# A change to a kernel

A Trainium2 kernel in Tile. Each change is traced through the code before it is run; then its result is given, and at the end why.

## The inputs

From the reference program:

~~~python
D_MODEL = 1024
BATCH = 1
SEQ = 2048
DEPTH = 2
DEC_BATCH = 1
DEC_SEQ = 64
PAST_LEN = 256
CHUNK = 64
HEAD_DIM = 64
N_HEADS_A = 16
N_KV_A = 2
WINDOW_A = 128
PAST_CHUNKS_A = WINDOW_A // CHUNK
N_HEADS_B = 16
PAST_CHUNKS_B = 8
REL_CLIP_B = 128
T5_BUCKETS = 32
T5_MAX_DIST = 128
WIDTH_A = N_HEADS_A * HEAD_DIM
WIDTH_B = N_HEADS_B * HEAD_DIM
IN_A = 2 * WIDTH_A + 2 * N_KV_A * HEAD_DIM
IN_B = 2 * WIDTH_B + 2 * N_HEADS_B * HEAD_DIM
EPS = 1e-6
NEG_INF = -1e30
kernel_name = 'hybrid_streaming_swa_sink_chunkband_step'
_drawn_inputs = setup_inputs
def setup_inputs(seed: int = 0) -> dict:
    key = jax.random.key(seed)
    ks = jax.random.split(key, 20)
    f32 = jnp.float32
    la = min(WINDOW_A, PAST_LEN)
    lb = min(PAST_CHUNKS_B * CHUNK, PAST_LEN)
    nrm = lambda k, shape, s=1.0: (jax.random.normal(k, shape, f32) * s).astype(f32)
    return {
        'x_prompt': nrm(ks[0], (BATCH, SEQ, D_MODEL)),
        'x_sample': nrm(ks[1], (DEC_BATCH, DEC_SEQ, D_MODEL)),
        'cache_k_a': nrm(ks[2], (DEC_BATCH, la, N_KV_A, HEAD_DIM)),
        'cache_v_a': nrm(ks[3], (DEC_BATCH, la, N_KV_A, HEAD_DIM)),
        'cache_k_b': nrm(ks[4], (DEC_BATCH, lb, N_HEADS_B, HEAD_DIM)),
        'cache_v_b': nrm(ks[5], (DEC_BATCH, lb, N_HEADS_B, HEAD_DIM)),
        't5_table': nrm(ks[6], (T5_BUCKETS, N_HEADS_A), 0.3),
        'norm_a': 1.0 + nrm(ks[7], (D_MODEL,), 0.02),
        'w_in_a': nrm(ks[8], (D_MODEL, IN_A), D_MODEL ** -0.5),
        'q_norm_a': 1.0 + nrm(ks[9], (HEAD_DIM,), 0.02),
        'k_norm_a': 1.0 + nrm(ks[10], (HEAD_DIM,), 0.02),
        'sinks_a': nrm(ks[11], (N_HEADS_A,), 0.5),
        'w_out_a': nrm(ks[12], (WIDTH_A, D_MODEL), WIDTH_A ** -0.5),
        'norm_b': 1.0 + nrm(ks[13], (D_MODEL,), 0.02),
        'w_in_b': nrm(ks[14], (D_MODEL, IN_B), D_MODEL ** -0.5),
        'q_norm_b': 1.0 + nrm(ks[15], (HEAD_DIM,), 0.02),
        'k_norm_b': 1.0 + nrm(ks[16], (HEAD_DIM,), 0.02),
        'rel_bias_b': nrm(ks[17], (N_HEADS_B, 2 * REL_CLIP_B + 1), 0.3),
        'w_out_b': nrm(ks[18], (WIDTH_B, D_MODEL), WIDTH_B ** -0.5),
    }
def setup_inputs(seed=0):
    import zlib
    import numpy as np
    out = dict(_drawn_inputs(seed))
    spreads = {}
    factors = {'t5_table': 2.804,
     'norm_a': 2.834,
     'q_norm_a': 8.0,
     'sinks_a': 64.0,
     'norm_b': 2.726,
     'q_norm_b': 8.0,
     'rel_bias_b': 4.377}
    for name, (base, spread) in spreads.items():
        noise = np.random.default_rng([zlib.crc32(name.encode()), seed]).standard_normal(out[name].shape)
        drawn = base * np.exp(spread * noise) if base else spread * noise
        out[name] = __import__('jax').numpy.asarray(drawn.astype(out[name].dtype))
    for name, factor in factors.items():
        out[name] = (out[name] * factor).astype(out[name].dtype)
    return out
~~~

## The kernel

This version passes the check below. Parts that the changes do not touch are left out, as marked.

~~~python
import math
from contextlib import ExitStack
import concourse.bass as bass
import concourse.tile as tile
from concourse import mybir
from concourse.masks import make_identity
from concourse._compat import with_exitstack
F32 = mybir.dt.float32
F32R = mybir.dt.float32r
AF = mybir.ActivationFunctionType
ALU = mybir.AluOpType
AX = mybir.AxisListType
P = 128
D = 1024
KC = 8
SEQ = 2048
TS = 64
TOK = SEQ + TS
UT = 256
NU = SEQ // UT
NT = SEQ // P
NO = 8
OT = TOK // NO
HD = 64
CA = 128
CB = 256
EPS = 1e-6
BIG = 1e30
VL = 383
WB = 3
XB = 3
# ... lines 32 to 65 left out
):
    nc = tc.nc
    cp = ctx.enter_context(tc.tile_pool(name="cp", bufs=1))
    sb = ctx.enter_context(tc.tile_pool(name="sb", bufs=2))
# ... lines 70 to 72 left out
    def const(shape, name, dt=F32):
        return cp.tile(shape, dt, tag=name, name=name)
    def t(tag, shape, bufs=2, dt=F32):
        uid[0] += 1
        return sb.tile(shape, dt, tag=tag, name=f"{tag}_{uid[0]}", bufs=bufs)
    def psum(tag, cols, bufs, pool=None):
# ... lines 79 to 82 left out
    load = nc.sync.dma_start
    store = nc.sync.dma_start
# ... lines 85 to 88 left out
    mhalf = const([P, 4], "mhalf")
    nc.vector.memset(mhalf, -0.5)
    gain = const([P, 2, KC], "gain")
# ... lines 92 to 94 left out
    qsc = const([P, 2], "qsc")
# ... lines 96 to 98 left out
    kgr = const([P, 2, 2 * HD], "kgr")
# ... lines 100 to 106 left out
    def bias_vectors_a():
        oh = t("res", [P, 2 * OT], 2)
# ... lines 109 to 125 left out
    def bias_tile(layer, head, corner):
        b = t("bias", [P, 256], 6)
        src = vec[layer, head, 0, 127:128]
        load(b, bass.AP(tensor=src.tensor, offset=src.offset, ap=[[VL - 1, P], [1, 256]]))
# ... lines 130 to 133 left out
    def copy_caches():
        store(ka_s[0:64, :], ck_a_rows[0][64:128, :])
        store(va_s[0:64, :], ck_a_rows[1][64:128, :])
        store(kb_s[0:192, :], ck_b_rows[0][64:256, :])
        store(vb_s[0:192, :], ck_b_rows[1][64:256, :])
    units = [(u, UT, [(2 * u, 0, P), (2 * u + 1, P, P)]) for u in range(NU)]
# ... lines 140 to 199 stand in the diff
            nc.tensor.matmul(ps[:, 2 * i : 2 * i + 2], part[:, i * P : (i + 1) * P], ones, start=True, stop=True)
        v = t("ms", [P, 4])
        w = len(tiles)
        nc.vector.tensor_scalar(
            v[:, : 2 * w], ps[:, : 2 * w], 1.0 / D, EPS, op0=ALU.mult, op1=ALU.add
        )
        tt = tiles[0][0]
        nc.gpsimd.tensor_tensor(
            rr[layer][:, tt : tt + w],
            v[:, : 2 * w].rearrange("p (i e) -> p i e", e=2)[:, :, 0],
            mhalf[:, :w],
            op=ALU.pow,
        )
    def project(tile_, xc, w, C, res):
# ... lines 214 to 221 stand in the diff
                nc.tensor.matmul(ps[:n, :C], xh[:, k % 2, :n], wl, start=False, stop=False)
                if k > 0:
                    nc.tensor.matmul(ps[:, :C], xh[:, k % 2, :], wh, start=False, stop=k == KC - 1)
                cost = 2 * C / 2400
            else:
                xh, xl = (a[:, k % 2, t0 : t0 + n] for a in (xh, xl))
                nc.tensor.matmul(ps[:n, :C], xh, wh, start=k == 0, stop=False)
                nc.tensor.matmul(ps[:n, :C], xh, wl, start=False, stop=False)
                nc.tensor.matmul(ps[:n, :C], xl, wh, start=False, stop=k == KC - 1)
                cost = 3 * C / 2400
            if k < KC - 1:
# ... lines 233 to 235 left out
    def scaled(layer, tt, n, dst, ps):
# ... lines 237 to 239 left out
        else:
            nc.scalar.activation(dst[:n], ps[n:], AF.Identity, scale=sc[n:])
            nc.vector.scalar_tensor_tensor(dst[:n], ps[:n], sc[:n], dst[:n], op0=ALU.mult, op1=ALU.add)
    def evacuate(layer, tt, n, ps, C, G, b=None):
        a = t("pa", [P, 384], 4)
        scaled(layer, tt, n, a[:, : C - G], ps[:, : C - G])
        if not G:
            return a
        if b is not None:
            scaled(layer, tt, n, b[:, :G], ps[:, C - G : C])
            return a
        b = t("pb", [P, 256], 5)
        scaled(layer, tt, n, b[:, :G], ps[:, C - G : C])
# ... lines 253 to 284 stand in the diff
    KSA = const([P, CB + TS], "KSA", F32R)
    KSB = const([P, CB + TS], "KSB", F32R)
# ... lines 287 to 299 stand in the diff
        if both:
            split_to(KSA[0:64, 0:C], KSA[64:128, 0:C], raw[0:64, :C])
            split_to(KSB[64:128, 0:C], KSB[0:64, 0:C], raw[64:128, :C])
        else:
            r2 = t("bias", [P, 256], 6)
            load(r2[0:64, :C], ktsrc[64:128, :])
            split_to(KSA[0:64, 0:C], KSA[64:128, 0:C], raw[0:64, :C])
            split_to(KSB[0:64, 0:C], KSB[64:128, 0:C], r2[0:64, :C])
        rv = t("bias", [P, 256], 6)
        rvv = rv[:, : C].rearrange("p (c h d) -> p c h d", h=2, d=HD)
        load(rvv, vsrc)
        nt = C // P
        for c in range(nt):
            split_to(VS[:, c, :, 0:HD], VS[:, c, :, HD:P], rvv[:, c])
    def transpose(out, in_):
# ... lines 315 to 325 stand in the diff
            self.jobs.append(j)
        def step(self):
            if self.gen is None:
                self.n += 1
                if self.n >= len(self.jobs):
                    return False
                if self.n == 0:
                    self.jobs[0].prefetch()
                    self.jobs[0].weights()
                if self.n + 1 < len(self.jobs):
                    nxt = self.jobs[self.n + 1]
                    nxt.prefetch()
                    if nxt.weights is not None:
                        nxt.weights()
                self.gen = self.jobs[self.n].gen()
            c = next(self.gen, None)
            if c is None:
# ... lines 343 to 348 stand in the diff
                pass
    filler = Filler()
    finished = {}
    def layer_a():
        items = []
        st = Item()
        st.w, st.x, st.bias = {}, {}, {}
        def add_unit(qd, unit):
            u, T, tiles = unit
# ... lines 358 to 375 stand in the diff
                    if qd == 0:
# ... lines 377 to 397 stand in the diff
                    if qd == 1 and u == 0 and t0 == 0:
                        bias_vectors_b()
                        copy_caches()
                    yield c
            for it in mine:
                filler.total += 8 * (2 if it.tile[2] < P else 3) * (512 if qd else 768) / 2400
                it.mark = filler.total
            filler.add(prefetch, weights if u == 0 else None, gen)
        for qd in range(4):
            for unit in units[:-2] + [units[-1], units[-2]]:
                add_unit(qd, unit)
        def keys(it, tp):
            tt, t0, n = it.tile
            gk = ksc[:, 0:1]
            if it.unit[0] == NU:
                kd = [a[:, CA : CA + TS] for a in (KSA, KSB)]
            else:
                kd = [a[:, tt * P : (tt + 1) * P] for a in (KA, KB)]
            for kk, rows in zip(kd, halves):
                nc.scalar.activation(kk[0:64], tp[rows], AF.Identity, scale=gk[rows])
            for kk, rows in zip(kd, halves):
                nc.vector.scalar_tensor_tensor(
                    kk[64:128], tp[rows], gk[rows], kk[0:64].bitcast(F32),
# ... lines 421 to 426 stand in the diff
                transpose(tp[:, 2 * n : 3 * n], it.kv[:n, 0:128])
            for j in range(2):
                transpose(tp[:, j * n : (j + 1) * n], it.pr[:n, j * P : (j + 1) * P])
            if it.qd == 0:
                keys(it, tp[:, 2 * n : 3 * n])
            it.q1 = q1 = t("q1", [P, 4, P], 2, F32R)
            it.q2 = q2 = t("q2", [64, 4, P], 2, F32R)
            d1 = [q1.rearrange("p (j e) s -> p j e s", e=2)[:, :, hh, :n] for hh in range(2)]
            d2 = [q2.rearrange("p (j e) s -> p j e s", e=2)[:, :, hh, :n] for hh in range(2)]
# ... lines 436 to 448 stand in the diff
            if qd not in st.bias:
                st.bias[qd] = [bias_tile(0, 4 * qd + h, True) for h in range(4)]
                if qd == 0:
                    load_cache(ckt_a, cv_a, CA, False)
            bias = st.bias[qd]
            kv = qd // 2
            K = (KA, KB)[kv]
            if u == NU:
                K = (KSA, KSB)[kv]
                k0, nk, b0 = 0, CA + TS, 0
                it.vts = [(VS[:, 0, kv], P), (VS[:TS, 1, kv], TS)]
            elif tt == 0:
                k0, nk, b0 = 0, P, P
                it.vts = [(VT[:, 0, kv], P)]
            else:
                k0, nk, b0 = (tt - 1) * P, 2 * P, 0
# ... lines 465 to 467 left out
            for h in range(4):
# ... lines 469 to 471 left out
                nc.tensor.matmul(Sv[h][:n, :nk], it.q1[:, h, :n], keys_, start=True, stop=False)
                nc.tensor.matmul(Sv[h][:n, :nk], it.q2[:, h, :n], keys_[0:64], start=False, stop=True)
            it.nm = nm = t("nm", [P, 4], 3)
            it.sm = sm = t("sm", [P, 4], 3)
            it.pe = []
            for j in range(2):
                p = t("p", [P, 640], 4)
# ... lines 479 to 494 stand in the diff
            nc.gpsimd.tensor_tensor(sm[:n], sm[:n], es[:n], op=ALU.add)
            nc.vector.reciprocal(sm[:n], sm[:n])
            it.G = G = t("G", [P, 256])
            nc.gpsimd.tensor_tensor(
                G[:n].rearrange("p (h d) -> p h d", d=HD),
                it.gate[:n].rearrange("p (h d) -> p h d", d=HD),
                sm[:n].unsqueeze(2).to_broadcast([n, 4, HD]),
                op=ALU.mult,
            )
        def values(it):
            qd = it.qd
# ... lines 506 to 508 left out
            hi, lo = [], []
            for c, (vt, kn) in enumerate(it.vts):
                PT = psum_a("sa", 512, 4)
                for h in range(4):
# ... lines 513 to 519 stand in the diff
                transpose(GT[:, j * n : (j + 1) * n], it.G[:n, j * P : (j + 1) * P])
            it.gt = gate_t(GT[:, : 2 * n].rearrange("p (j s) -> p j s", j=2), n)
        def outputs(it):
            qd = it.qd
            tt, t0, n = it.tile
            hi, lo = it.hi, it.lo
            O = psum("o", 512, 1)
            m = len(it.vts)
            for c, (vt, kn) in enumerate(it.vts):
                nc.tensor.matmul(O[:, : 4 * n], vt, hi[c], start=c == 0, stop=False)
                nc.tensor.matmul(O[:, : 4 * n], vt, lo[c], start=False, stop=c == m - 1)
            finish_pairs(
# ... lines 532 to 534 left out
                og[0][:, 2 * qd : 2 * qd + 2, tt * P : tt * P + n],
            )
            key = 0, it.unit[0]
            finished[key] = finished.get(key, 0) + 1
        def pipeline():
            N = len(items)
            for i in range(-3, N + 1):
                c0 = filler.done
# ... lines 543 to 553 stand in the diff
                filler.to(c0 + 0.95 * (end - c0))
                if 0 <= i - 1:
                    outputs(items[i - 1])
                filler.to(end)
                assert i + 3 >= N or items[i + 3].ready
        return pipeline
    def gate_t(GT, n):
        J = GT.shape[1]
        gt = t("gt", [P, 256], 1)
        gtv = gt[:, : J * n].rearrange("p (j s) -> p j s", j=J)
        nc.scalar.activation(gtv, GT, AF.Identity, scale=0.5)
        return gtv
    def finish_pairs(Ov, gtv, n, dst):
        J = gtv.shape[1]
        o1 = t("o1", [P, 256])
        o1v = o1[:, : J * n].rearrange("p (j s) -> p j s", j=J)
        for hh, rows in enumerate(halves):
            nc.scalar.copy(o1v[rows], Ov[64:128, :, hh, :])
        for hh, rows in enumerate(halves):
# ... lines 573 to 575 left out
    def layer_b():
        its = []
        st = Item()
        st.w, st.x, st.bias = {}, {}, {}
        def add_unit(hp, unit):
            u, T, tiles = unit
            it = Item()
            it.hp, it.unit, it.ready = hp, unit, False
            its.append(it)
            last = u == NU
            cols = slice(2 * hp * HD, (2 * hp + 2) * HD)
# ... lines 587 to 616 stand in the diff
            it.mark = filler.total
            filler.add(prefetch, weights if u == 0 else None, gen)
        for hp in range(8):
# ... lines 620 to 625 stand in the diff
                load_cache(ckt_b[it.hp], cv_b[it.hp], CB, True)
            tp = psum("tp", 512, 1)
            for pr, (tt, t0, n) in zip(it.prs, tiles):
                for j in range(2):
                    transpose(tp[:, j * T + t0 : j * T + t0 + n], pr[:n, j * P : (j + 1) * P])
            it.q1 = q1 = t("q1", [P, 2, UT], 2, F32R)
            it.q2 = q2 = t("q2", [P, UT], 2, F32R)
            if u == NU:
                kd = [a[:, CB : CB + TS] for a in (KSA, KSB)]
            else:
                kd = [a[:, u * UT : (u + 1) * UT] for a in (KA, KB)]
            qt = [tp[r, 0:T] for r in halves]
            kt = [tp[r, T : 2 * T] for r in halves]
# ... lines 639 to 654 stand in the diff
            if hp not in st.bias:
                st.bias[hp] = [bias_tile(1, 2 * hp + e, False) for e in range(2)]
            bias = st.bias[hp][h]
# ... lines 658 to 663 stand in the diff
                it.base = 0 if last else max(tt - 4, 0)
            if last:
                K, k0, nk = (KSA, KSB)[h], 0, CB + TS
                near, b0 = P, 0
            else:
                kt0 = max(tt - 4, 0)
                K, k0, nk = (KA, KB)[h], kt0 * P, (tt - kt0 + 1) * P
                near, b0 = max(nk - 256, 0), 256 - min(nk, 256)
            S = psum_b("sb", 1024, 2)
            rows = halves[h]
            o = 512 - near
            for c0, c1 in ((0, near), (near, nk)):
                if c0 == c1:
                    continue
                kk = K[:, k0 + c0 : k0 + c1]
                dst = S[:n, o + c0 : o + c1]
                nc.tensor.matmul(dst, it.q1[:, h, t0 : t0 + n], kk, start=True, stop=False)
                nc.tensor.matmul(dst, it.q2[rows, t0 : t0 + n], kk[rows], start=False, stop=True)
            nmh = it.nm[:n, 2 * i + h : 2 * i + h + 1]
            if near:
                if nk == 5 * P:
# ... lines 685 to 700 stand in the diff
                it.G = G = t("G", [P, 256])
                for e in range(len(tiles)):
                    nc.gpsimd.tensor_tensor(
                        G[:n, e * P : (e + 1) * P].rearrange("p (h d) -> p h d", d=HD),
                        it.gate[:n, e].rearrange("p (h d) -> p h d", d=HD),
                        it.sm[:n, 2 * e : 2 * e + 2].unsqueeze(2).to_broadcast([n, 2, HD]),
                        op=ALU.mult,
                    )
        def values(it, i, h):
            u, T, tiles = it.unit
# ... lines 711 to 715 left out
            if last:
                sizes, kb = [P, P, TS], 0
# ... lines 718 to 720 left out
            PT = psum_b("sb", 1024, 2)
            PTv = PT.rearrange("p (c x) -> p c x", x=P)
            for c, kn in enumerate(sizes):
                transpose(PTv[:kn, c, :n], it.p[i, h][:n, c * P : c * P + kn])
            full = sum(kn == P for kn in sizes)
            groups = [(0, full, P)]
# ... lines 727 to 737 stand in the diff
            last = u == NU
            n = tiles[0][2]
            sizes = it.sizes
            if h == 0:
                it.O = psum("o", 512, 1)
            else:
                GT = psum("tp", 512, 1)
                for e, (_, t0, _) in enumerate(tiles):
                    transpose(GT[:, t0 : t0 + n], it.G[:n, e * P : (e + 1) * P])
                gt = gate_t(GT[:, :T].rearrange("p (j s) -> p j s", j=1), T)
# ... lines 748 to 758 left out
            for x, (vt, c, kn, q0, q1_) in enumerate(mm):
                dst = it.O[:, h * T + q0 : h * T + q1_]
                nc.tensor.matmul(dst, vt, it.ph[h][:kn, c, q0:q1_], start=x == 0, stop=False)
                nc.tensor.matmul(dst, vt, it.pl[h][:kn, c, q0:q1_], start=False, stop=x == len(mm) - 1)
            if h == 1:
                finish_pairs(
                    it.O[:, : 2 * T].rearrange("p (j e s) -> p j e s", j=1, e=2),
                    gt,
                    T,
                    og[1][:, it.hp : it.hp + 1, u * UT : u * UT + T],
# ... lines 769 to 776 stand in the diff
                c0 = filler.done
                end, near = c0 + PACE_B * len(heads), 1e9
                if x + 2 < len(its):
                    near = its[x + 2].mark
                    end = max(near, min(end, its[x + 3].mark - 1.0 if x + 3 < len(its) else end))
                def goal(s):
# ... lines 783 to 792 stand in the diff
                    if pend is not None:
                        outputs(*pend)
                    pend = nxt
                    goal(2 * y + 2)
# ... lines 797 to 799 left out
                assert x + 2 >= len(its) or its[x + 2].ready
            values(*prev)
            filler.to(filler.done + 2.6)
            if pend is not None:
                outputs(*pend)
            filler.to(filler.done + 2.6)
            outputs(prev[0], prev[2])
        return pipeline
    def output_jobs(layer, half, xin, xout):
        st = Item()
        st.x = {}
        def weights():
            st.w = load_weights((w_o_a, w_o_b)[layer][half], 512, None)
        def add_unit(j):
            o = j * OT
            def prefetch():
                for u, T, tiles in units:
                    if u * UT < o + OT and u * UT + T > o:
                        assert finished[layer, u] == (4 * len(tiles), 8)[layer]
# ... lines 819 to 824 stand in the diff
                        c = 4 * half + m
                        res = t("res", [P, 2 * OT], 2)
                        rv = res.rearrange("p (k s) -> p k s", k=2)
# ... lines 828 to 835 stand in the diff
                        if k < KC - 1:
                            yield 3 * OT / 2400
                    nc.vector.tensor_tensor(rv[:, m % 2], ps[:, :OT], rv[:, m % 2], op=ALU.add)
                    if m % 2:
                        store(xout[:, c : c + 2, o : o + OT], rv)
                    if m == 3:
                        key = ("x1", "y")[layer], j
                        finished[key] = finished.get(key, 0) + 1
                    yield 3 * OT / 2400
            filler.total += 96 * OT / 2400
# ... lines 846 to 848 left out
    with tc.manual_schedule(engines={mybir.EngineType.PE}):
        attend_a = layer_a()
        for half in range(2):
            output_jobs(0, half, x0, x1)
        attend_b = layer_b()
        for half in range(2):
            output_jobs(1, half, x1, y)
        with tc.tile_pool(name="pa", bufs=4, space=bass.MemoryType.PSUM) as scores_pool[0]:
# ... lines 857 to 862 stand in the diff
    (P, 2 * HD),
    (P, 2 * HD),
    (512, D),
    (512, D),
    (P, 2 * HD),
    (P, 2 * HD),
# ... lines 869 to 871 left out
def _t5_onehot():
# ... lines 873 to 878 left out
    oh = np.zeros((32, VL), np.float32)
    oh[b, np.arange(VL)] = 1.0
    return oh
def kernel(**inputs):
# ... lines 883 to 894 left out
    ins = {}
# ... lines 896 to 945 left out
    for name, arr in ins.items():
        arr = np.ascontiguousarray(arr)
        arrays[f"in_{name}_dram"] = arr
        args.append(
            nc.dram_tensor(f"in_{name}_dram", arr.shape, _mybir.dt.from_np(arr.dtype), kind="ExternalInput").ap()
        )
    for i, shape in enumerate(_OUTS):
        args.append(nc.dram_tensor(f"out_{i}_dram", shape, _mybir.dt.float32, kind="ExternalOutput").ap())
# ... lines 954 to 961 left out
~~~

## The check

Each version is built for the chip and then run in the instruction-level simulator with its race detector on. The run must end, and the outputs must be finite and agree with the reference within bounds. A version can fail by a data race, a semaphore race, a deadlock, NaN or inf, wrong values, a read of memory that it has not written, or a refusal by the build. The simulator fills memory that was never written with NaN and refuses most reads of bytes that still belong to an earlier tile. Tile gives a tile its slot at its first write; tiles of one tag take their slots in the order in which the code first writes them, while other ready work may be reordered; a deadlock over slots is found when the kernel is built.

## Change 1, to the kernel above

~~~diff
--- before.py
+++ after.py
@@ -140,60 +140,142 @@
     units.append((NU, TS, [(NT, 0, TS)]))
     og = [dr.tile([P, KC, TOK], F32, tag=n, name=n) for n in ("oga", "ogb")]
     x1 = dr.tile([P, KC, TOK], F32, tag="x1", name="x1")
+    class Item:
+        pass
+    class Background:
+        def __init__(self):
+            self.queue, self.anchors, self.cost = [], {}, 0.0
+        def put(self, cost, fn):
+            it = Item()
+            it.fn, it.cost = fn, cost
+            self.queue.append(it)
+            self.cost += cost
+            return it
+        def anchor(self, *instructions):
+            for r in instructions:
+                self.anchors[r.ins.engine] = r.ins
+        def run(self, it):
+            if it.fn is None:
+                return
+            fn, it.fn = it.fn, None
+            self.queue.remove(it)
+            self.cost -= it.cost
+            traced = nc.cur_bb.bb.instructions
+            start = len(traced)
+            fn()
+            for x in traced[start:]:
+                a = self.anchors.get(x.engine)
+                if a is not None:
+                    tc.add_manual_dep(
+                        x, a.name,
+                        mybir.DependencyInfo(mybir.DependencyClass.NoSync, mybir.DependencyReason.DATA),
+                        reason="background",
+                    )
+        def drain(self, budget):
+            while self.queue and budget > 0:
+                budget -= self.queue[0].cost
+                self.run(self.queue[0])
+        def share(self, least, parts):
+            self.drain(max(least, self.cost / parts))
+    bg = Background()
     def load_weights(src, C, g):
         res = []
         J = 512 // C
-        for c in range(KC // J):
-            raw = t("wraw", [P, 512], WB)
-            rv = raw.rearrange("p (k c) -> p k c", k=J)
-            load(rv, src[c // 2, :, J * (c % 2) : J * (c % 2 + 1), :])
-            wh = t("wh", [P, J, C], 12, F32R)
-            wl = t("wl", [P, J, C], 12, F32R)
-            if g is None:
-                nc.scalar.copy(wh, rv)
-                nc.vector.tensor_tensor(wl, rv, wh.bitcast(F32), op=ALU.subtract)
-            else:
-                for j in range(J):
-                    s = gain[:, g, J * c + j : J * c + j + 1]
-                    nc.scalar.activation(wh[:, j, :], rv[:, j, :], AF.Identity, scale=s)
-                    nc.vector.scalar_tensor_tensor(
-                        wl[:, j, :], rv[:, j, :], s, wh[:, j, :].bitcast(F32),
-                        op0=ALU.mult, op1=ALU.subtract,
-                    )
+        n = KC // J
+        raws = []
+        def fetch():
+            c = len(raws)
+            if c < n:
+                raw = t("wraw", [P, 512], WB)
+                rv = raw.rearrange("p (k c) -> p k c", k=J)
+                load(rv, src[c // 2, :, J * (c % 2) : J * (c % 2 + 1), :])
+                raws.append(rv)
+        def split(c, w):
+            def fn():
+                rv = raws[c]
+                w.h = wh = t("wh", [P, J, C], 12, F32R)
+                w.l = wl = t("wl", [P, J, C], 12, F32R)
+                if g is None:
+                    nc.scalar.copy(wh, rv)
+                    nc.vector.tensor_tensor(wl, rv, wh.bitcast(F32), op=ALU.subtract)
+                else:
+                    for j in range(J):
+                        s = gain[:, g, J * c + j : J * c + j + 1]
+                        nc.scalar.activation(wh[:, j, :], rv[:, j, :], AF.Identity, scale=s)
+                        nc.vector.scalar_tensor_tensor(
+                            wl[:, j, :], rv[:, j, :], s, wh[:, j, :].bitcast(F32),
+                            op0=ALU.mult, op1=ALU.subtract,
+                        )
+                fetch()
+            return fn
+        for _ in range(WB):
+            fetch()
+        for c in range(n):
+            w = Item()
+            w.item = bg.put(0.66, split(c, w))
             for j in range(J):
-                res.append((wh[:, j, :], wl[:, j, :]))
+                res.append((w, j))
         return res
-    def load_act(src, o, T, squares=None, joint=False):
-        res = []
-        for c in range(4):
-            raw = t("xraw", [P, 2 * OT], XB)
-            rv = raw[:, : 2 * T].rearrange("p (k s) -> p k s", k=2)
-            load(rv, src[:, 2 * c : 2 * c + 2, o : o + T])
-            if joint:
-                xh = t("xh", [P, 2, 2 * T], 8, F32R)
-                nc.scalar.copy(xh[:, :, :T], rv)
-                nc.gpsimd.tensor_tensor(xh[:, :, T:], rv, xh[:, :, :T].bitcast(F32), op=ALU.subtract)
-                res.append((xh, None))
-            else:
-                xh = t("xh", [P, 2, T], 8, F32R)
-                xl = t("xl", [P, 2, T], 8, F32R)
-                nc.scalar.copy(xh, rv)
-                nc.gpsimd.tensor_tensor(xl, rv, xh.bitcast(F32), op=ALU.subtract)
-                res.append((xh, xl))
-            if squares is not None:
+    def weights_of(w, k):
+        wt, j = w[k]
+        bg.run(wt.item)
+        return wt.h[:, j, :], wt.l[:, j, :]
+    def load_act(src, o, T, squares=False, joint=False):
+        x = Item()
+        x.parts, x.items, x.squares, x.sum = [], [], [], []
+        raws = []
+        def fetch():
+            c = len(raws)
+            if c < 4:
+                raw = t("xraw", [P, 2 * OT], XB)
+                rv = raw[:, : 2 * T].rearrange("p (k s) -> p k s", k=2)
+                load(rv, src[:, 2 * c : 2 * c + 2, o : o + T])
+                raws.append(rv)
+        def split(c):
+            def fn():
+                if len(raws) <= c:
+                    bg.run(x.squares[c - XB])
+                rv = raws[c]
+                if joint:
+                    xh = t("xh", [P, 2, 2 * T], 8, F32R)
+                    nc.scalar.copy(xh[:, :, :T], rv)
+                    nc.gpsimd.tensor_tensor(xh[:, :, T:], rv, xh[:, :, :T].bitcast(F32), op=ALU.subtract)
+                    x.parts.append((xh, None))
+                else:
+                    xh = t("xh", [P, 2, T], 8, F32R)
+                    xl = t("xl", [P, 2, T], 8, F32R)
+                    nc.scalar.copy(xh, rv)
+                    nc.gpsimd.tensor_tensor(xl, rv, xh.bitcast(F32), op=ALU.subtract)
+                    x.parts.append((xh, xl))
+                if not squares:
+                    fetch()
+            return fn
+        def square(c):
+            def fn():
                 s2 = t("sqx", [P, 2, T], 1)
-                nc.scalar.activation(s2, rv, AF.Square)
+                nc.scalar.activation(s2, raws[c], AF.Square)
                 part = t("sqr", [P, 2 * T if joint else T], 2)
                 nc.vector.tensor_tensor(part[:, :T], s2[:, 0], s2[:, 1], op=ALU.add)
-                if squares:
-                    nc.vector.tensor_tensor(squares[0][:, :T], squares[0][:, :T], part[:, :T], op=ALU.add)
+                if x.sum:
+                    nc.vector.tensor_tensor(x.sum[0][:, :T], x.sum[0][:, :T], part[:, :T], op=ALU.add)
                 else:
-                    squares.append(part)
-        if joint and squares:
-            nc.vector.tensor_copy(squares[0][:, T:], squares[0][:, :T])
-        return res
+                    x.sum.append(part)
+                if joint and c == 3:
+                    nc.vector.tensor_copy(x.sum[0][:, T:], x.sum[0][:, :T])
+                fetch()
+            return fn
+        for _ in range(XB):
+            fetch()
+        for c in range(4):
+            x.items.append(bg.put(0.52, split(c)))
+            if squares:
+                x.squares.append(bg.put(0.7, square(c)))
+        return x
     rr = [const([P, NT + 1], f"rms{l}") for l in range(2)]
-    def token_scales(layer, unit, part):
+    def token_scales(layer, unit, x):
+        for q in x.squares:
+            bg.run(q)
+        part = x.sum[0]
         _, T, tiles = unit
         ps = psum("pj", 512, 2)
         for i, (tt, t0, n) in enumerate(tiles):
@@ -214,8 +296,8 @@
         tt, t0, n = tile_
         ps = psum("pj", 512, 2)
         for k in range(KC):
-            wh, wl = w[k]
-            xh, xl = xc[k // 2]
+            wh, wl = weights_of(w, k)
+            xh, xl = xc.parts[k // 2]
             if xl is None:
                 if k == 0:
                     nc.tensor.matmul(ps[:, :C], xh[:, k % 2, :], wh, start=True, stop=False)
@@ -253,32 +335,41 @@
         return a, b
     def head_norm(n, src):
         H = src.shape[1] // HD
-        sq = t("sq", [P, 256], 2)
-        f = t("f", [P, 4], 3)
-        fv = f[:n, :H]
-        for h in range(H):
-            c = slice(h * HD, (h + 1) * HD)
-            nc.vector.tensor_tensor_reduce(
-                out=sq[:n, c], in0=src[:, c], in1=src[:, c], op0=ALU.mult, op1=ALU.add,
-                scale=1.0, scalar=HD * EPS, accum_out=fv[:, h : h + 1],
-            )
-        nc.gpsimd.tensor_tensor(fv, fv, mhalf[:n, :H], op=ALU.pow)
-        sv = src.rearrange("p (h d) -> p h d", d=HD)
-        nc.vector.tensor_tensor(sv, sv, fv.unsqueeze(2).to_broadcast([n, H, HD]), op=ALU.mult)
+        f = []
+        def squares():
+            sq = t("sq", [P, 256], 2)
+            f.append(t("f", [P, 4], 3))
+            fv = f[0][:n, :H]
+            for h in range(H):
+                c = slice(h * HD, (h + 1) * HD)
+                nc.vector.tensor_tensor_reduce(
+                    out=sq[:n, c], in0=src[:, c], in1=src[:, c], op0=ALU.mult, op1=ALU.add,
+                    scale=1.0, scalar=HD * EPS, accum_out=fv[:, h : h + 1],
+                )
+            nc.gpsimd.tensor_tensor(fv, fv, mhalf[:n, :H], op=ALU.pow)
+        def scale():
+            fv = f[0][:n, :H]
+            sv = src.rearrange("p (h d) -> p h d", d=HD)
+            nc.vector.tensor_tensor(sv, sv, fv.unsqueeze(2).to_broadcast([n, H, HD]), op=ALU.mult)
+        return [bg.put(0.15 * H, squares), bg.put(0.1 * H, scale)]
     def gate(n, g):
-        W = g.shape[1]
-        e = t("sq", [P, 256], 2)
-        nc.scalar.activation(e[:n, :W], g, AF.Tanh, scale=0.5)
-        nc.vector.scalar_tensor_tensor(g, e[:n, :W], 1.0, g, op0=ALU.add, op1=ALU.mult)
+        def fn():
+            W = g.shape[1]
+            e = t("sq", [P, 256], 2)
+            nc.scalar.activation(e[:n, :W], g, AF.Tanh, scale=0.5)
+            nc.vector.scalar_tensor_tensor(g, e[:n, :W], 1.0, g, op0=ALU.add, op1=ALU.mult)
+        return [bg.put(0.3, fn)]
     def split_v(n, src, vt):
         sv = src.rearrange("p (h d) -> p h d", d=HD)
         nc.scalar.copy(vt[:n, :, 0:HD], sv)
         nc.gpsimd.tensor_tensor(vt[:n, :, HD:P], sv, vt[:n, :, 0:HD].bitcast(F32), op=ALU.subtract)
     def store_kv(layer, n, kn, v, kdst, vdst):
-        ko = t("ko", [P, 2 * HD], 1)
-        nc.gpsimd.tensor_tensor(ko[:n], kn, kgr[:n, layer, :], op=ALU.mult)
-        store(kdst, ko[:n])
-        store(vdst, v)
+        def fn():
+            ko = t("ko", [P, 2 * HD], 1)
+            nc.gpsimd.tensor_tensor(ko[:n], kn, kgr[:n, layer, :], op=ALU.mult)
+            store(kdst, ko[:n])
+            store(vdst, v)
+        return bg.put(0.1, fn)
     KA = const([P, SEQ], "KA", F32R)
     KB = const([P, SEQ], "KB", F32R)
     VT = const([P, NT, 2, P], "VT", F32R)
@@ -287,13 +378,14 @@
     VS = const([P, 3, 2, P], "VS", F32R)
     def split_to(dst_hi, dst_lo, src, scale=None):
         if scale is None:
-            nc.scalar.copy(dst_hi, src)
-            nc.vector.tensor_tensor(dst_lo, src, dst_hi.bitcast(F32), op=ALU.subtract)
+            a = nc.scalar.copy(dst_hi, src)
+            b = nc.vector.tensor_tensor(dst_lo, src, dst_hi.bitcast(F32), op=ALU.subtract)
         else:
-            nc.scalar.activation(dst_hi, src, AF.Identity, scale=scale)
-            nc.vector.scalar_tensor_tensor(
+            a = nc.scalar.activation(dst_hi, src, AF.Identity, scale=scale)
+            b = nc.vector.scalar_tensor_tensor(
                 dst_lo, src, scale, dst_hi.bitcast(F32), op0=ALU.mult, op1=ALU.subtract
             )
+        return a, b
     def load_cache(ktsrc, vsrc, C, both):
         raw = t("bias", [P, 256], 6)
         load(raw[:, :C], ktsrc)
@@ -315,11 +407,10 @@
         n = in_.shape[0]
         nc.tensor.transpose(out, in_, ident[:n, :n])
     halves = [slice(0, 64), slice(64, 128)]
-    class Item:
-        pass
     class Filler:
         def __init__(self):
             self.jobs, self.n, self.gen, self.done, self.total = [], -1, None, 0.0, 0.0
+            self.attending = False
         def add(self, prefetch, weights, gen):
             j = Item()
             j.prefetch, j.weights, j.gen = prefetch, weights, gen
@@ -343,6 +434,8 @@
                 self.gen = None
                 return self.step()
             self.done += c
+            if not self.attending:
+                bg.drain(0.6 * c)
             return True
         def to(self, mark):
             while self.done < mark - 0.01 and self.step():
@@ -358,18 +451,19 @@
             mine = []
             for tl in tiles:
                 it = Item()
-                it.qd, it.unit, it.tile, it.ready = qd, unit, tl, False
+                it.qd, it.unit, it.tile, it.ready, it.todo = qd, unit, tl, False, []
                 mine.append(it)
             items.extend(mine)
             def prefetch():
-                sqs = [] if qd == 0 else None
-                st.x[qd, u] = load_act(x0, u * UT, T, sqs, T == TS), sqs
+                st.x[qd, u] = load_act(x0, u * UT, T, qd == 0, T == TS)
             def weights():
                 if qd == 0:
                     st.wkv = load_weights(w_kv_a, 256, 0)
                 st.w[qd] = load_weights(w_qg_a[qd], 512, 0)
             def gen():
-                xc, sqs = st.x.pop((qd, u))
+                xc = st.x.pop((qd, u))
+                for q in xc.items:
+                    bg.run(q)
                 for it in mine:
                     tt, t0, n = it.tile
                     last = u == NU
@@ -377,21 +471,20 @@
                         out = []
                         c = yield from project(it.tile, xc, st.wkv, 256, out)
                         if t0 == 0:
-                            token_scales(0, unit, sqs[0])
+                            token_scales(0, unit, xc)
                         it.kv = pr = evacuate(0, tt, n, out[0], 256, 0)
                         kn, v = pr[:n, 0:128], pr[:n, 128:256]
-                        head_norm(n, kn)
                         split_v(n, v, VS[:, 1] if last else VT[:, tt])
+                        it.todo = head_norm(n, kn)
                         if last:
-                            store_kv(0, n, kn, v, ka_s[64:128, :], va_s[64:128, :])
+                            it.todo.append(store_kv(0, n, kn, v, ka_s[64:128, :], va_s[64:128, :]))
                         elif tt == NT - 1:
-                            store_kv(0, n, kn, v, ka_p, va_p)
+                            it.todo.append(store_kv(0, n, kn, v, ka_p, va_p))
                         yield c
                     out = []
                     c = yield from project(it.tile, xc, st.w[qd], 512, out)
                     it.pr, it.gate = evacuate(0, tt, n, out[0], 512, 256)
-                    head_norm(n, it.pr[:n, 0:256])
-                    gate(n, it.gate[:n])
+                    it.todo += head_norm(n, it.pr[:n, 0:256]) + gate(n, it.gate[:n])
                     it.ready = True
                     if qd == 0 and u == 0 and t0 == 0:
                         bias_vectors_a()
@@ -421,6 +514,8 @@
                     op0=ALU.mult, op1=ALU.subtract,
                 )
         def queries(it):
+            for q in it.todo:
+                bg.run(q)
             n = it.tile[2]
             tp = psum("tp", 512, 1)
             if it.qd == 0:
@@ -436,13 +531,18 @@
             src = [tp[r, : 2 * n].rearrange("p (j s) -> p j s", j=2) for r in halves]
             for hh, rows in enumerate(halves):
                 nc.scalar.activation(d1[hh][rows], src[hh], AF.Identity, scale=qsc[rows, 0:1])
-            for hh, rows in enumerate(halves):
-                nc.vector.scalar_tensor_tensor(
-                    d2[hh], src[hh], qsc[rows, 0:1], d1[hh][rows].bitcast(F32),
-                    op0=ALU.mult, op1=ALU.subtract,
-                )
-                nc.vector.tensor_copy(d1[hh][halves[1 - hh]], d1[hh][rows].bitcast(F32))
+            def low(hh, rows):
+                def fn():
+                    nc.vector.scalar_tensor_tensor(
+                        d2[hh], src[hh], qsc[rows, 0:1], d1[hh][rows].bitcast(F32),
+                        op0=ALU.mult, op1=ALU.subtract,
+                    )
+                    nc.vector.tensor_copy(d1[hh][halves[1 - hh]], d1[hh][rows].bitcast(F32))
+                return fn
+            it.todo = [bg.put(0.6, low(hh, rows)) for hh, rows in enumerate(halves)]
         def scores(it):
+            for q in it.todo:
+                bg.run(q)
             qd = it.qd
             u = it.unit[0]
             tt, t0, n = it.tile
@@ -479,16 +579,17 @@
                 pv = p[:, :512].rearrange("p (h k) -> p h k", h=2)
                 it.pe.append(pv)
                 for h in (2 * j, 2 * j + 1):
-                    nc.vector.tensor_tensor_reduce(
+                    mi = nc.vector.tensor_tensor_reduce(
                         out=Sv[h][:n, :nk], in0=Sv[h][:n, :nk], in1=bias[h][:n, b0 : b0 + nk],
                         op0=ALU.add, op1=ALU.min, scale=1.0,
                         scalar=nsink[:n, 4 * qd + h : 4 * qd + h + 1], accum_out=nm[:n, h : h + 1],
                     )
                 for h in (2 * j, 2 * j + 1):
-                    nc.scalar.activation(
+                    ex = nc.scalar.activation(
                         pv[:n, h % 2, :nk], Sv[h][:n, :nk], AF.Exp,
                         scale=-1.0, bias=nm[:n, h : h + 1], accum_out=sm[:n, h : h + 1],
                     )
+            bg.anchor(mi, ex)
             es = t("es", [P, 4], 3)
             nc.gpsimd.tensor_tensor(es[:n], nm[:n], sink[:n, 4 * qd : 4 * qd + 4], op=ALU.add)
             nc.scalar.activation(es[:n], es[:n], AF.Exp)
@@ -513,7 +614,7 @@
                     transpose(PT[:kn, h * n : (h + 1) * n], it.pe[h // 2][:n, h % 2, c * P : c * P + kn])
                 hi.append(ph[:kn, 2 * c : 2 * c + 2, :].rearrange("p a b -> p (a b)")[:, : 4 * n])
                 lo.append(pl[:kn, 2 * c : 2 * c + 2, :].rearrange("p a b -> p (a b)")[:, : 4 * n])
-                split_to(hi[c], lo[c], PT[:kn, : 4 * n])
+                bg.anchor(*split_to(hi[c], lo[c], PT[:kn, : 4 * n]))
             it.hi, it.lo = hi, lo
             GT = psum("tp", 512, 1)
             for j in range(2):
@@ -543,11 +644,14 @@
                 end = c0 + 5.2
                 if i + 3 < N:
                     end = max(items[i + 3].mark, c0 + AVG_A)
+                filler.attending = i >= 0
                 if 0 <= i < N:
                     scores(items[i])
+                    bg.share(1.0, 4)
                 filler.to(c0 + 0.3 * (end - c0))
                 if 0 <= i - 1:
                     values(items[i - 1])
+                    bg.share(1.0, 4)
                 filler.to(c0 + 0.9 * (end - c0))
                 if 0 <= i + 2 < N:
                     queries(items[i + 2])
@@ -587,30 +691,30 @@
             def prefetch():
                 for j in range(NO):
                     assert finished["x1", j] == 2 or j * OT >= u * UT + T
-                sqs = [] if hp == 0 else None
-                st.x[hp, u] = load_act(x1, u * UT, T, sqs, T == TS), sqs
+                st.x[hp, u] = load_act(x1, u * UT, T, hp == 0, T == TS)
             def weights():
                 st.w[hp] = load_weights(w_in_b[hp], 512, 1)
             def gen():
-                xc, sqs = st.x.pop((hp, u))
-                it.prs = []
+                xc = st.x.pop((hp, u))
+                for q in xc.items:
+                    bg.run(q)
+                it.prs, it.todo = [], []
                 it.gate = t("pb", [P, 2, P], 5)
                 for e, (tt, t0, n) in enumerate(tiles):
                     out = []
                     c = yield from project((tt, t0, n), xc, st.w[hp], 512, out)
                     if hp == 0 and e == 0:
-                        token_scales(1, unit, sqs[0])
+                        token_scales(1, unit, xc)
                     pr = evacuate(1, tt, n, out[0], 512, P, it.gate[:, e])
                     it.prs.append(pr)
                     v, kn = pr[:n, 256:384], pr[:n, 128:256]
-                    head_norm(n, pr[:n, 0:256])
                     split_v(n, v, VS[:, 2] if last else VT[:, tt])
-                    gate(n, it.gate[:n, e])
+                    it.todo += head_norm(n, pr[:n, 0:256]) + gate(n, it.gate[:n, e])
                     if last:
-                        store_kv(1, n, kn, v, kb_s[192:256, cols], vb_s[192:256, cols])
+                        it.todo.append(store_kv(1, n, kn, v, kb_s[192:256, cols], vb_s[192:256, cols]))
                     elif tt >= NT - 4:
                         o = (tt - (NT - 4)) * P
-                        store_kv(1, n, kn, v, kb_p[o : o + P, cols], vb_p[o : o + P, cols])
+                        it.todo.append(store_kv(1, n, kn, v, kb_p[o : o + P, cols], vb_p[o : o + P, cols]))
                     it.ready = e == len(tiles) - 1
                     yield c
             filler.total += 8 * (6 if T == UT else 2) * 512 / 2400
@@ -620,6 +724,8 @@
             for unit in units[:-2] + [units[-1], units[-2]]:
                 add_unit(hp, unit)
         def queries(it):
+            for q in it.todo:
+                bg.run(q)
             u, T, tiles = it.unit
             gk = ksc[:, 1:2]
             if u == 1:
@@ -639,16 +745,19 @@
             for hh, rows in enumerate(halves):
                 nc.scalar.activation(q1[rows, hh, :T], qt[hh], AF.Identity, scale=qsc[rows, 1:2])
                 nc.scalar.activation(kd[hh][rows], kt[hh], AF.Identity, scale=gk[rows])
-            for hh, rows in enumerate(halves):
-                nc.vector.scalar_tensor_tensor(
-                    q2[rows, :T], qt[hh], qsc[rows, 1:2], q1[rows, hh, :T].bitcast(F32),
-                    op0=ALU.mult, op1=ALU.subtract,
-                )
-                nc.vector.scalar_tensor_tensor(
-                    kd[hh][halves[1 - hh]], kt[hh], gk[rows], kd[hh][rows].bitcast(F32),
-                    op0=ALU.mult, op1=ALU.subtract,
-                )
-                nc.vector.tensor_copy(q1[halves[1 - hh], hh, :T], q1[rows, hh, :T].bitcast(F32))
+            def low(hh, rows):
+                def fn():
+                    nc.vector.scalar_tensor_tensor(
+                        q2[rows, :T], qt[hh], qsc[rows, 1:2], q1[rows, hh, :T].bitcast(F32),
+                        op0=ALU.mult, op1=ALU.subtract,
+                    )
+                    nc.vector.scalar_tensor_tensor(
+                        kd[hh][halves[1 - hh]], kt[hh], gk[rows], kd[hh][rows].bitcast(F32),
+                        op0=ALU.mult, op1=ALU.subtract,
+                    )
+                    nc.vector.tensor_copy(q1[halves[1 - hh], hh, :T], q1[rows, hh, :T].bitcast(F32))
+                return fn
+            it.todo = [bg.put(1.0, low(hh, rows)) for hh, rows in enumerate(halves)]
         def scores(it, i, h):
             u, T, tiles = it.unit
             hp = it.hp
@@ -658,6 +767,8 @@
             last = u == NU
             tt, t0, n = tiles[i]
             if i == 0 and h == 0:
+                for q in it.todo:
+                    bg.run(q)
                 it.sm = t("sm", [P, 4], 3)
                 it.nm = t("nm", [P, 4], 3)
                 it.p, it.ph, it.pl = {}, {}, {}
@@ -685,16 +796,17 @@
                     nc.vector.memset(S[64:128, o : o + 64], BIG)
                 nc.vector.tensor_reduce(nmh, S[:n, o:512], axis=AX.X, op=ALU.min)
             nv = S[:n, 512 : o + nk]
-            nc.vector.tensor_tensor_reduce(
+            mi = nc.vector.tensor_tensor_reduce(
                 out=nv, in0=nv, in1=bias[:n, b0 : b0 + nk - near],
                 op0=ALU.add, op1=ALU.min, scale=1.0,
                 scalar=nmh if near else 3e38, accum_out=nmh,
             )
             it.p[i, h] = p = t("p", [P, 640], 4)
-            nc.scalar.activation(
+            ex = nc.scalar.activation(
                 p[:n, :nk], S[:n, o : o + nk], AF.Exp,
                 scale=-1.0, bias=nmh, accum_out=it.sm[:n, 2 * i + h : 2 * i + h + 1],
             )
+            bg.anchor(mi, ex)
             if i == len(tiles) - 1 and h == 1:
                 w = 2 * len(tiles)
                 nc.vector.reciprocal(it.sm[:n, :w], it.sm[:n, :w])
@@ -727,11 +839,11 @@
             if last:
                 groups.append((2, 1, TS))
             for c, m, kn in groups:
-                split_to(
+                bg.anchor(*split_to(
                     it.ph[h][:kn, kb + c : kb + c + m, t0 : t0 + n],
                     it.pl[h][:kn, kb + c : kb + c + m, t0 : t0 + n],
                     PTv[:kn, c : c + m, :n],
-                )
+                ))
             it.sizes = sizes
         def outputs(it, h):
             u, T, tiles = it.unit
@@ -769,8 +881,10 @@
                 )
                 finished[1, u] = finished.get((1, u), 0) + 1
         def pipeline():
+            filler.attending = False
             filler.to(its[1].mark)
             queries(its[0])
+            filler.attending = True
             prev = pend = None
             for x, it in enumerate(its):
                 heads = [(i, h) for h in range(2) for i in range(len(it.unit[2]))]
@@ -783,10 +897,12 @@
                     filler.to(c0 + min((end - c0) * s / (2 * len(heads)), (near - c0) * s / 4))
                 for y, (i, h) in enumerate(heads):
                     scores(it, i, h)
+                    bg.share(0.7, 8)
                     goal(2 * y + 1)
                     nxt = None
                     if prev is not None:
                         values(*prev)
+                        bg.share(0.7, 8)
                         if prev[1] == len(prev[0].unit[2]) - 1:
                             nxt = prev[0], prev[2]
                     prev = it, i, h
@@ -819,6 +935,8 @@
                 st.x[j] = load_act(og[layer], o, OT)
             def gen():
                 oc = st.x.pop(j)
+                for q in oc.items:
+                    bg.run(q)
                 w = st.w
                 for m in range(4):
                     if m % 2 == 0:
@@ -828,8 +946,8 @@
                         load(rv, xin[:, c : c + 2, o : o + OT])
                     ps = psum("pj", 512, 2)
                     for k in range(KC):
-                        oh, ol = (a[:, k % 2, :] for a in oc[k // 2])
-                        wh, wl = (a[:, m * P : (m + 1) * P] for a in w[k])
+                        oh, ol = (a[:, k % 2, :] for a in oc.parts[k // 2])
+                        wh, wl = (a[:, m * P : (m + 1) * P] for a in weights_of(w, k))
                         nc.tensor.matmul(ps[:, :OT], wh, oh, start=k == 0, stop=False)
                         nc.tensor.matmul(ps[:, :OT], wh, ol, start=False, stop=False)
                         nc.tensor.matmul(ps[:, :OT], wl, oh, start=False, stop=k == KC - 1)
@@ -857,6 +975,7 @@
             attend_a()
         with tc.tile_pool(name="pb", bufs=2, space=bass.MemoryType.PSUM) as scores_pool[0]:
             attend_b()
+        filler.attending = False
         filler.to(filler.total)
 _OUTS = [
     (P, KC, TOK),
~~~

### Trace

1. The diff, hunk by hunk.
   - `Background`: a queue of deferred closures. `run` traces one and adds NoSync edges to anchors; `drain` pops from the front.
   - `load_weights`: `WB` (3) raw loads are traced at the call. Each `split(c)` is queued and traces one further `fetch()`. Tags `wraw` (3 bufs), `wh`, `wl` (12).
   - `load_act`: the same with `XB` (3) raws. Tags `xraw`, `xh`, `xl`, `sqx`, `sqr`. With squares, the next fetch sits in `square(c)`.
   - `token_scales` and `project` force the items they need.
   - `head_norm`, `gate`, `store_kv`: deferred; tags `f`, `sq`, `ko`.
   - `split_to` returns its instructions. `Filler.step` drains when not attending.
   - Layer A and B `gen`, `queries`, `scores`, `values`, `pipeline`: items forced through `it.todo`, low halves deferred, anchors set, `share` called.
   - `output_jobs`: items forced, weights through `weights_of`.

2. Deferred head norm and gate: can a consumer be traced before its producer? `queries` begins with `for q in it.todo: bg.run(q)`, ahead of the transposes of `it.pr`. The list holds norm, scale, gate and any store in order. `run` returns early when `fn` is None, so a drained item is not traced twice. The two norm halves share `f[0]`, and the queue puts `squares` ahead of `scale`. That closes the order question.

3. Deferred low halves: `queries` puts `low(0)` and `low(1)` into `it.todo`; `scores` runs both before its matmuls read `q2` and the copied half of `q1`. In layer B this happens at `i == 0 and h == 0`, before the first read. The closures take `hh, rows` as arguments, so there is no late binding. Nothing is read before it is written here.

4. Operands: the moved instructions keep their engines and memories. GpSimd receives `rv`, `xh`, `fv`, `ko`, all SBUF, so the Trainium skill's ban on GpSimd touching PSUM is respected. The vector reads of `tp` in `low` are unchanged.

5. First `Filler.step`, by hand. `n` becomes 0, so `jobs[0].prefetch()` and `jobs[0].weights()` run; then, in the same call, `nxt.prefetch()` of job 1 runs. Job 1 is unit 1 of qd 0, and its weights are None because `weights if u == 0 else None`. Only after that is `jobs[0].gen()` made.

6. `xraw` in that call. For unit 0, `for _ in range(XB): fetch()` traces loads a0, a1, a2. For unit 1 it traces b0, b1, b2. Nothing has run a split or a square between them. Job 0's `gen` then runs `for q in xc.items`: splits 0, 1, 2 of unit 0. With `squares` true, `if not squares: fetch()` does not fetch. Split 3 finds `len(raws) <= c` (3 <= 3) and runs `x.squares[0]`, whose end calls `fetch()` and traces a3. The first-write order of `xraw` is therefore a0 a1 a2 b0 b1 b2 a3.

7. Can a3 get a slot? With 3 slots, a3 is the seventh tile, so four earlier tiles must be released: a0, a1, a2 and one of b0, b1, b2. Each b tile is read by its own `split(c)` and `square(c)`, and a release waits on all accessors. Split b0 does `nc.scalar.copy(xh, rv)` into a new `xh` tile. When is that `xh` first written? Tag `xh` is written in code order. Split a3 is traced in job 0's `gen` ahead of any unit 1 split: the queue places unit 1 items behind unit 0's, and the loop over `xc.items` completes before the first yield. So `xh` of a3 precedes `xh` of b0.

8. The chain: load a3 needs b0, b1 or b2 released; any of these needs its unit 1 split, which first-writes `xh`; that write must follow the `xh` write of split a3; split a3 reads a3. Eight `xh` buffers do not help, since tag order binds, not the count. Could freely reordered ready work break the circle? Squares of unit 1 could go early as far as tag order allows, but the unit 1 split is also an accessor and stays behind. The cycle remains.

9. `wraw` shows the same circle independently. For qd 0, `load_weights(w_kv_a, 256, 0)` has J = 2, n = 4, and traces k0, k1, k2. `load_weights(w_qg_a[qd], 512, 0)` has J = 1, n = 8, and traces g0, g1, g2 at once. k3 is traced only by the fetch at the end of split k0. The order is k0 k1 k2 g0 g1 g2 k3. k3 needs a g tile released, which needs a g split that first-writes `wh`; `wh` of split k3 comes earlier.

10. Can a g split be traced before k3's? The queue holds k splits ahead of g splits; `drain` takes from the front, and `weights_of` in the kv projection forces k splits at k = 0, 2, 4, 6. The 512-wide projection comes afterwards. So no g split precedes, and this second circle stands.

11. Was the earlier code subject to it? There, each loop trip loaded a raw and traced its readers before the next load, so tile c + 3 waited only on readers already in front of it. The new interleaving of two callers creates the circle. For layer A qd 1 to 3 a single 512-wide weight load is self-consistent, so the fault lies first at the start.

12. Remaining places, briefly. The anchor edges are NoSync on the same engine and point backward in trace order, since anchors are set before `run`; they add no forward edge. The `pow` on GpSimd has no anchor. `rr[layer]` is written by `token_scales` before `evacuate` reads it. The omitted lines around the pools do not bear on the circles.

13. Weighing: operand legality and deferred order close. Two slot circles, in `xraw` and `wraw`, follow from the very first filler step, and neither depends on timing. The build should find that load a3 or k3 can never receive a slot. Forecast: a deadlock over slots, reported while building.

Verdict before the run: it deadlocks (chance of passing: 4 in 100).

### Result

The version deadlocked.

~~~text
DeadlockException: Deadlock detected!
Tile xraw_21_147 (needed by I-148, InstDMACopy from kernel.py::232) is waiting for a slot of tag 'xraw' of pool 'sb' (bufs=3); all of that tag's slots are held by xraw_10_125, xraw_11_127, xraw_12_129.
Tile wraw_27_160 (needed by I-161, InstDMACopy from kernel.py::191) is waiting for a slot of tag 'wraw' of pool 'sb' (bufs=3); all of that tag's slots are held by wraw_7_119, wraw_8_121, wraw_9_123.
If the tiles on a line above must be live at the same time, raise bufs= for their tag or give some of them another tag.
  line 1073, in kernel: with _tile.TileContext(nc, schedule_with_timeline_sim=True) as tc:
~~~

## Trying a fix

Steps 6 to 10 found this: `xraw_21_147` is unit 0's fourth load, behind unit 1's `xraw_10_125`, `xraw_11_127`, `xraw_12_129`; `wraw_27_160` is `k3`, behind `wraw_7_119`, `wraw_8_121`, `wraw_9_123`. Each tag needs one queue across callers, with loads issued as last readers are traced.

~~~diff
--- before.py
+++ after.py
@@ -179,4 +179,13 @@
             self.drain(max(least, self.cost / parts))
     bg = Background()
+    wloads, xloads = Item(), Item()
+    wloads.free, wloads.queue = WB, []
+    xloads.free, xloads.queue = XB, []
+    def issue(s, freed, fns):
+        s.free += freed
+        s.queue.extend(fns)
+        while s.free and s.queue:
+            s.free -= 1
+            s.queue.pop(0)()
     def load_weights(src, C, g):
         res = []
@@ -207,8 +216,7 @@
                             op0=ALU.mult, op1=ALU.subtract,
                         )
-                fetch()
+                issue(wloads, 1, [])
             return fn
-        for _ in range(WB):
-            fetch()
+        issue(wloads, 0, [fetch] * n)
         for c in range(n):
             w = Item()
@@ -249,5 +257,5 @@
                     x.parts.append((xh, xl))
                 if not squares:
-                    fetch()
+                    issue(xloads, 1, [])
             return fn
         def square(c):
@@ -263,8 +271,7 @@
                 if joint and c == 3:
                     nc.vector.tensor_copy(x.sum[0][:, T:], x.sum[0][:, :T])
-                fetch()
+                issue(xloads, 1, [])
             return fn
-        for _ in range(XB):
-            fetch()
+        issue(xloads, 0, [fetch] * 4)
         for c in range(4):
             x.items.append(bg.put(0.52, split(c)))
~~~

A raw load is now traced only after the last reader of the load three places earlier in its tag, so neither circle can form. Splits are forced in queue order, and split 3 still runs square 0 to obtain its raw. No buffer is added. The remaining risk is a second wait that the early stop hid, such as a deferred `low` holding the single `tp` slot while later transposes wait; the printed orders look sound. Chance of passing: 84 in 100.

The patched version passed the check.

The pass confirms that both circles are gone with `WB` and `XB` at 3, and no wait hidden behind them appeared, the feared one on `tp` included. It does not test the two halves apart, and the patched version was not run on a chip. The patch cures the fault for the check. It gives up three early `xraw` loads in job 1's prefetch, which now wait for unit 0's squares to be traced, and the three early `wraw` loads of `w_qg_a[0]`, which now wait for splits of `w_kv_a` to be traced.

## Why change 1 failed

The rule, stated with the check, is that tiles of one tag are first written in the order in which the code writes them. A load that comes behind another caller's tiles can therefore never get a slot when those tiles hold every slot of the tag and the readers that would release them must wait for that load.

In the kernel before the change, each trip of a load loop traced a raw's readers before the next load, so no caller left a load owing when the next caller began.

On a chip. The build stops while the instructions are being ordered, so no program exists and nothing reaches a chip.

The trace in hindsight. Steps 5 to 10 decided it and hold: the first filler step, then both circles. The message settles step 8's doubt about reordering for `xraw`: the three holders are unit 1's tiles. Step 12 set aside left-out lines around the pools, and nothing in the result depends on them. Of the deferred `low` reads of the one-buffer `tp`, step 4 checked only that they are unchanged, and the trace did not examine how long they hold the buffer; the patched version leaves those lines as they are and passed.

To carry over. When a load loop becomes a few early fetches plus deferred ones, write out the first-write order of the load tag and of the tag its readers write, across every caller that fetches before an earlier caller has finished; a late fetch behind another caller's tiles can close a circle.
